# A change to a kernel

A Trainium2 kernel in Tile. Each change is traced through the code before it is run; then its result is given, and at the end why.

## The inputs

From the reference program:

~~~python
D_MODEL = 1024
BATCH = 1
SEQ = 512
DEPTH = 2
GRID_W = 64
CTX_LEN = 256
EPS = 1e-6
NEG_INF = -1e30
ROPE_THETA = 10000.0
Q_BLOCK = 128
DA_HEADS = 4
DA_HEAD_DIM = 64
DA_QK_WIDTH = DA_HEADS * 2 * DA_HEAD_DIM
DA_V_WIDTH = DA_HEADS * 2 * DA_HEAD_DIM
ROPE_AXIS = DA_HEAD_DIM // 2
ROPE_HALF = ROPE_AXIS // 2
SG_CHUNK = 128
SG_GROUPS = 4
SG_WIDTH = 512
SG_GROUP_DIM = SG_WIDTH // SG_GROUPS
NA_HEADS = 8
NA_HEAD_DIM = 64
NA_WIDTH = NA_HEADS * NA_HEAD_DIM
NA_ROWS_MAX = 8
NA_COLS = 16
N_BRANCH = 3
BRANCH_WIDTH = 512
OFF_KA = 0
OFF_VA = OFF_KA + DA_QK_WIDTH
OFF_KC = OFF_VA + DA_V_WIDTH
OFF_VC = OFF_KC + NA_WIDTH
KV_COLS = OFF_VC + NA_WIDTH
OFF_QA = KV_COLS
OFF_QC = OFF_QA + DA_QK_WIDTH
OFF_ZB = OFF_QC + NA_WIDTH
OFF_GATE = OFF_ZB + 2 * SG_WIDTH
IN_COLS = OFF_GATE + N_BRANCH * D_MODEL
N_GROUPS = 4
EXPERTS_PER_GROUP = 8
N_EXPERTS = N_GROUPS * EXPERTS_PER_GROUP
TOP_K = 2
D_EXPERT = 512
MOE_BLOCK = 128
~~~

The reference program's inputs, by name, type and shape:

~~~text
x: float32 [1, 512, 1024]
c: float32 [1, 1024]
ctx: float32 [1, 256, 1024]
c_ctx: float32 [1024]
w_ada: float32 [2, 1024, 6144]
b_ada: float32 [2, 6144]
g_norm_mix: float32 [2, 1024]
g_norm_ffn: float32 [2, 1024]
w_in: float32 [2, 1024, 7168]
da_lambda: float32 [2, 4, 64]
da_subln_g: float32 [2, 128]
sg_ln_g: float32 [2, 512]
sg_ln_b: float32 [2, 512]
sg_w: float32 [2, 4, 128, 128]
sg_b: float32 [2, 4, 128]
na_rpb: float32 [2, 8, 15, 31]
w_branch: float32 [2, 3, 512, 1024]
w_out: float32 [2, 1024, 1024]
moe_w_group: float32 [2, 1024, 4]
moe_b_group: float32 [2, 4]
moe_w_router: float32 [2, 1024, 32]
moe_b_router: float32 [2, 32]
moe_w_gate: float32 [2, 32, 1024, 512]
moe_w_up: float32 [2, 32, 1024, 512]
moe_w_down: float32 [2, 32, 512, 1024]
g_final: float32 [1024]
~~~

## The kernel

This version passes the check below. Parts that the changes do not touch are left out, as marked.

~~~python
import math
from contextlib import ExitStack
import numpy as np
import concourse.bass as bass
import concourse.tile as tile
from concourse import mybir
from concourse.bass import ds
from concourse._compat import with_exitstack
# ... lines 9 to 14 stand in the diff
AX = mybir.AxisListType
PSUM = bass.MemoryType.PSUM
DRAM = bass.MemoryType.DRAM
D = 1024
KC = 8
TL = 512
TC = 256
T0 = TL + TC
# ... lines 23 to 30 stand in the diff
    def __init__(self, lift=None, **rings):
        self.ops, self.rings, self.lift = [], rings, lift or {}
    def step(self, segs, fn, after=(), take=(), give=(), kind=None, turn=0):
        ways = segs if isinstance(segs, list) else [segs]
        self.ops.append((ways, fn, [x for x in after if x is not None], take, give, (kind, turn)))
        return len(self.ops) - 1
    def run(self):
        n = len(self.ops)
        weight, left, follow = [0.0] * n, [len(op[2]) for op in self.ops], [[] for _ in range(n)]
        for i in reversed(range(n)):
            weight[i] += min(sum(c + 0.2 for _, c in w) for w in self.ops[i][0])
            for j in self.ops[i][2]:
                follow[j].append(i)
                weight[j] = max(weight[j], weight[i])
        for i in range(n):
            kind, turn = self.ops[i][5]
            weight[i] += self.lift.get(kind, 0.0) + turn * self.lift.get("turn", 0.0)
# ... lines 48 to 50 left out
        while todo:
            ready = []
            for i in todo:
                ways, fn, after, take, give, kind = self.ops[i]
                t0 = max([0.0] + [end[j] + 0.15 for j in after])
                for r in take:
                    k = len(taken[r]) - self.rings[r]
                    if k >= 0:
                        t0 = max(t0, given.get((r, taken[r][k]), 1e9))
# ... lines 60 to 88 left out
            for j in follow[i]:
                left[j] -= 1
                if not left[j]:
                    todo.append(j)
        assert len(end) == n
@with_exitstack
def backbone(ctx: ExitStack, tc: tile.TileContext, a, out, dbg=None):
    nc = tc.nc
    dbg = dbg or {}
    V, S, G, PE, SP = nc.vector, nc.scalar, nc.gpsimd, nc.tensor, nc.sync
    const = ctx.enter_context(tc.tile_pool(name="const", bufs=1, reuse_waits="tile"))
    big = ctx.enter_context(tc.tile_pool(name="big", bufs=1, reuse_waits="tile"))
    dram = ctx.enter_context(tc.tile_pool(name="dram", bufs=1, space=DRAM))
    ctx.enter_context(tc.manual_schedule())
    def bt(slot, shape, dt, name):
        return big.tile(shape, dt, tag=f"b{slot}", name=name)
    jp = bt(4, [128, 128], F32, "jp")
    G.iota(jp, pattern=[[1, 128]], base=0, channel_multiplier=-1, allow_small_or_imprecise_dtypes=True)
    ident = const.tile([128, 128], F32, name="ident")
    V.tensor_scalar(ident, jp, 0.0, None, op0=ALU.is_equal)
    tri = const.tile([128, 128], BF, name="tri")
    V.tensor_scalar(tri, jp, 0.0, None, op0=ALU.is_gt)
    onesb = const.tile([128, 128], BF, name="onesb")
    V.memset(onesb, 1.0)
    epst = const.tile([128, 1], F32, name="epst")
    V.memset(epst, EPS)
    mhalf = const.tile([128, 1], F32, name="mhalf")
    V.memset(mhalf, -0.5)
    pidx = const.tile([128, 1], F32, name="pidx")
# ... lines 118 to 127 stand in the diff
    V.memset(cpad, 0.0)
    S.activation(cpad[:, :, 0:2], cvec, AF.Silu)
    vecs = const.tile([128, 4, KC], F32, name="vecs")
    SP.dma_start(vecs, a["gvec"])
    bada = const.tile([128, 2, 48], F32, name="bada")
    SP.dma_start(bada, a["b_ada"])
    gsub = const.tile([128, 2], F32, name="gsub")
    SP.dma_start(gsub, a["gsub"])
    lamv = bt(2, [128, 2, 4, 64], F32, "lamv")
    SP.dma_start(lamv, a["lam"].rearrange("(o l) f d -> o l f d", o=1).to_broadcast([128, 2, 4, 64]))
    rbias = const.tile([128, 2, 36], F32, name="rbias")
    SP.dma_start(rbias, a["rbias"].rearrange("(o l) e -> o l e", o=1).to_broadcast([128, 2, 36]))
    modT = [const.tile([128, 2, 48], F32, name=f"mod{l}") for l in range(2)]
    V.memset(modT[1], 0.0)
    nlam = const.tile([128, 2], F32, name="nlam")
    gpost = const.tile([128, 2], F32, name="gpost")
    lt = bt(3, [128, 2, 2, 64], F32, "lt")
    ls = const.tile([128, 2, 2], F32, name="ls")
    for l in range(2):
        li = 0.8 - 0.6 * math.exp(-0.3 * l)
        for i in range(2):
            V.tensor_mul(lt[:, l, i, :], lamv[:, l, 2 * i, :], lamv[:, l, 2 * i + 1, :])
        V.reduce_sum(ls[:, l, :], lt[:, l], axis=AX.X)
# ... lines 151 to 154 left out
    hnext = dram.tile([TL, D], F32, name="hnext")
# ... lines 156 to 160 left out
    yb = [dram.tile([2 * (T0, TL)[l], D], F32, name=f"yb{l}") for l in range(2)]
    def split(hi, lo, x, eng=None):
        S.copy(hi, x)
        (eng or V).tensor_sub(lo, x, hi.bitcast(F32))
    def rownorm(pool, x, o, more=None):
        if more is None:
            more = pool.tile([128, 3], F32, tag="rn", name="rn", bufs=4)
# ... lines 168 to 182 left out
    def row_bc(t, src, eng=None):
        (eng or SP).dma_start(t, src.rearrange("(o d) -> o d", o=1).to_broadcast([128, D]))
    SV, SH, SL = (0, 1), (2, 3), (4, 5)
    SIDE = (("left", "right"), ("right", "left"))
    def mixer(l, comb):
        last = l == 1
        TT = TL if last else T0
        NT = TT // 128
        st = ExitStack()
        wp = st.enter_context(tc.tile_pool(name=f"w{l}", bufs=3, side=SIDE[l][0], reuse_waits="tile"))
        pps = ExitStack()
        pp = pps.enter_context(tc.tile_pool(name=f"pp{l}", bufs=1, space=PSUM, reuse_waits="tile"))
        nms = ExitStack()
        nm = nms.enter_context(tc.tile_pool(name=f"nm{l}", bufs=1, side=SIDE[l][0], reuse_waits="tile"))
        nps = nms.enter_context(tc.tile_pool(name=f"np{l}", bufs=1, space=PSUM, reuse_waits="tile"))
        mod = modT[l]
        plan = []
# ... lines 200 to 216 left out
        raw, ready, at, pool2, gone = {}, {}, {"n": 0}, {}, set()
# ... lines 218 to 221 left out
        def pump(most=2):
# ... lines 223 to 227 left out
            for i, j in sorted(todo)[:most]:
                k = seq[i]
                src = a["w_" + k[0]][l, k[1]]
                raw[i] = wp.tile([128, KC, 256], F32, tag=f"wr{j}", name="wr", bufs=1)
                SP.dma_start(raw[i], src)
        def wsplit(i, most=2, way=0):
# ... lines 234 to 259 left out
        ns = 1 if last else 2
# ... lines 261 to 311 left out
            ps = nps.tile([128, 512], F32, tag="nt", name="nt", bufs=4)
# ... lines 313 to 324 left out
        def proj_w(w, sub, lo, n, tag="pj"):
# ... lines 326 to 391 left out
        def first_units(comb):
            wv = Weave(nt=4, t=4, pj=2)
            ps_, ts_, ws, pj = {}, {}, {}, {}
            loads, got = {}, {}
            def turn(nt, g):
                ps = ps_[nt, g] = nps.tile([128, 512], F32, tag="nt", name="nt", bufs=4)
# ... lines 398 to 416 left out
            def high(nt, g):
                t, hi, _ = part(nt, g)
                V.tensor_copy(hi, t)
            def low(nt, g, way):
                t, hi, lo = part(nt, g)
# ... lines 422 to 436 left out
            wait = {x: wv.step(((f"dma{i}", 2.0),), lambda: None, [i]) for x, i in loads.items()}
# ... lines 438 to 486 left out
        p1 = p1s.enter_context(tc.tile_pool(name=f"p1{l}", bufs=1, side="left", reuse_waits="tile"))
        T_pool = pps.enter_context(tc.tile_pool(name=f"tp{l}", bufs=1, space=PSUM, reuse_waits="tile"))
        s_pool = pps.enter_context(ExitStack())
        SP_ = {"da": s_pool.enter_context(tc.tile_pool(name=f"sp{l}", bufs=1, space=PSUM, reuse_waits="tile"))}
        Q = [p1.tile([128, 2, 2, TT], F32R, name="Q0")]
        p1.tile([128, TL], F32, tag="sc", name="sc", bufs=4)
        Q.append(p1.tile([128, 2, 2, TT], F32R, name="Q1"))
# ... lines 494 to 507 left out
        def one(eng, cost, fn, after=(), **kw):
            return wv.step(((eng, cost),), fn, after, **kw)
        def pick(ways, fn, after=(), **kw):
            return wv.step([((e, c),) for e, c in ways], lambda w=0: fn(ways[w][0]), after, **kw)
        eng_of = {A_: S, V_: V, G_: G}
        def copy(e, o, i):
            (S.copy if e == A_ else eng_of[e].tensor_copy)(o, i)
        held_e = [one("none", 0.0, lambda: None, take=("E",)) for _ in range(3)]
        cut, used = {}, {}
        def half(i, h):
            c = slice(4 * h, 4 * h + 4)
            return ready[i][0][:, c], ready[i][1][:, c], raw[i][:, c]
        def wcopy(i, h, e):
# ... lines 521 to 523 left out
            hi, _, x = half(i, h)
            copy(e, hi, x)
        def wsub(i, h, e):
            hi, lo, x = half(i, h)
# ... lines 528 to 531 left out
        def splits(i):
            got = [cut[i - 2][1][1] if i - 2 in cut else None]
            x = one("none", 0.0, lambda: None, got)
            got = one(f"dma{i}", 5.5 if got[0] is not None else 0.0, lambda: None, [x])
            cut[i] = []
            prev = cut[i - 1][1][1] if i - 1 in cut else None
            for h in range(2):
                x = pick(((A_, 0.95),), lambda e, h=h: wcopy(i, h, e), [got, prev] + (used.get(i - 2, []) if not h else []), kind='s')
                y = pick(((V_, 1.14), (G_, 2.3)), lambda e, h=h: wsub(i, h, e), [x, prev], kind='s')
                cut[i].append((x, y))
                prev = y
        def prod(i, nm, step_):
            def go(cost, chunks, what, after=()):
                box, x = {}, None
                n = KC // chunks
                for j in range(chunks):
                    k0 = j * n
# ... lines 549 to 559 left out
                    box["ps"] = pp.tile([128, 512], F32, tag="pj", name="pj", bufs=2)
# ... lines 561 to 568 left out
                    box["ps"] = pp.tile([128, 512], F32, tag="pj", name="pjx", bufs=2)
# ... lines 570 to 590 left out
        for nt in range(NT):
# ... lines 592 to 624 left out
            ps = box["ps"] = pp.tile([128, 512], F32, tag="pj", name="sgp", bufs=2)
# ... lines 626 to 652 left out
        def vdrain(nm, u, nt, box, e):
# ... lines 654 to 656 left out
        def values(i, nm):
# ... lines 658 to 660 left out
            for nt in range(6):
                box, f, x = go(2.56, 2, nt, sps if nm == "va" else ())
                x = pick(((A_, 0.26), (V_, 0.34)), lambda e, nt=nt, box=box: vdrain(nm, u, nt, box, e), after=
# ... lines 664 to 680 left out
        def pair(i, n):
# ... lines 682 to 769 left out
        before = {}
# ... lines 771 to 773 left out
        def da_unit(h, qb):
            lat = qb < 4
            nk = T0 if lat else TC
            k0 = 0 if lat else TL
# ... lines 778 to 807 left out
            def TE(i0, i1):
                tr = t["tr", i0] = T_pool.tile([128, 512], F32, tag="tr", name="tr", bufs=2)
# ... lines 810 to 886 left out
        def na_unit(hp, j, ob):
# ... lines 888 to 926 left out
            def TE(m):
                tr = t["tr", m] = T_pool.tile([128, 512], F32, tag="tr", name="tr", bufs=2)
# ... lines 929 to 934 left out
            def AV():
# ... lines 936 to 939 left out
                for b, (c, _, vts) in enumerate(blocks):
                    cc = c if lat else slice(b * 128, (b + 1) * 128)
# ... lines 942 to 992 left out
        def to_na():
            s_pool.close()
            SP_["na"] = s_pool.enter_context(tc.tile_pool(name=f"sn{l}", bufs=1, space=PSUM, reuse_waits="tile"))
# ... lines 996 to 1035 left out
        p2 = p2s.enter_context(tc.tile_pool(name=f"p2{l}", bufs=1, side="left", reuse_waits="tile"))
        pp = p2s.enter_context(tc.tile_pool(name=f"pq{l}", bufs=1, space=PSUM, reuse_waits="tile"))
        ad["jk"] = lambda s, d: p2.tile(s, d, tag="jk", name="jk", bufs=1)
        ad["mt"] = lambda s: p2.tile(s, F32, tag=f"mr{s[0]}", name="mr", bufs=1)
        ad["pt"] = lambda: pp.tile([128, 512], F32, tag="pg", name="mrp", bufs=4)
        mt = None
# ... lines 1042 to 1044 left out
                ps = pp.tile([128, 512], F32, tag="pg", name="pg", bufs=4)
# ... lines 1046 to 1066 left out
        def msplit(k):
            hi, lo, x = mh[k // 4][:, k % 4, :TT], ml[k // 4][:, k % 4, :TT], mt[:, k, :TT]
            S.copy(hi, x)
            (G if k in (2, 4, 6) else V).tensor_sub(lo, x, hi.bitcast(F32))
        for bi, i in enumerate((1, 0, 2)):
# ... lines 1072 to 1080 left out
            for cp in range(4):
# ... lines 1082 to 1088 left out
                bh = p2.tile([128, 4, 256], F32R, tag="bh", name="bh", bufs=2)
                bl = p2.tile([128, 4, 256], F32R, tag="bl", name="bl", bufs=2)
                split(bh, bl, br)
                for sub in range(2):
# ... lines 1093 to 1096 left out
                    if mt is None:
                        mt = p2.tile([128, KC, TT], F32, name="mt")
# ... lines 1099 to 1128 left out
        wo = ts.enter_context(tc.tile_pool(name=f"wo{l}", bufs=1, side="left", reuse_waits="tile"))
        pool2["p"] = wo
        rp = ts.enter_context(tc.tile_pool(name=f"r{l}", bufs=1, side="left", reuse_waits="tile"))
        rqs = ExitStack()
        rq = rqs.enter_context(tc.tile_pool(name=f"rq{l}", bufs=1, space=PSUM, reuse_waits="tile"))
        pp = ts.enter_context(tc.tile_pool(name=f"rps{l}", bufs=1, space=PSUM, reuse_waits="tile"))
        hs = [bt(i, [128, 3, D], F32, "hr") for i in SV]
        rw = rp.tile([128, KC, 36], F32, name="rw")
        route = Router(l, NT, rq)
# ... lines 1138 to 1143 left out
        for nt in range(NT):
# ... lines 1145 to 1153 left out
        def post(n, nt, ps):
# ... lines 1155 to 1157 left out
            st_ = st8[nt]
# ... lines 1159 to 1175 left out
        def turn_(nt):
            x = xnr.pop(nt)
            xt = xts[nt] = rp.tile([128, KC, 128], F32, tag="xt", name="xt", bufs=1)
            for g in range(2):
                tr = pp.tile([128, 512], F32, tag="tr", name="tr", bufs=2)
# ... lines 1181 to 1184 left out
        def logits(nt):
            xt = xts.pop(nt)
            for k in range(KC):
                PE.matmul(route.lps[:, nt, :], xt[:, k, :], rw[:, k, :], start=(k == 0), stop=(k == KC - 1))
        for n in range(2):
            w = outs(n) if n else wout
            def part(nt, ps, ks):
                c = slice(nt * 128, nt * 128 + 128)
                for k in ks:
# ... lines 1194 to 1197 left out
                    PE.matmul(ps, xk(mh, k, c), rl, start=False, stop=False)
                    PE.matmul(ps, xk(ml, k, c), rh, start=False, stop=(k == KC - 1))
            def pout():
                return pp.tile([128, 512], F32, tag="po", name="po", bufs=2)
            if n == 0:
                pss = [pout(), pout()]
                for ks in (range(KC - 1), (KC - 1,)):
                    for nt in range(2):
                        part(nt, pss[nt], ks)
            for nt in range(NT):
# ... lines 1208 to 1211 left out
                else:
                    ps = pout()
                    part(nt, ps, range(KC))
                if n and nt:
                    logits(nt - 1)
                post(n, nt, ps)
        turn_(NT - 1)
        logits(NT - 1)
        ts.close()
        st.close()
        route.stack = rqs
        return hs, route
    class Carve:
        def __init__(self, t):
# ... lines 1226 to 1232 stand in the diff
            v = v if dt == F32 else v.bitcast(dt)[:, :n]
            d = "abcd"[:len(shape) - 1]
            return v.rearrange(f"p ({' '.join(d)}) -> p {' '.join(d)}", **{x: y for x, y in zip(d, shape[1:])})
    class Router:
# ... lines 1237 to 1250 stand in the diff
            V.tensor_tensor(eq, x, self.bc(mx, n), op=ALU.is_equal)
            V.tensor_mul(eq, eq, self.dsc[:, None, :n].to_broadcast([128, N, n]))
            km = self.rp.tile([128, N], F32, name=nm + "k")
            V.reduce_max(km, eq, axis=AX.X)
            V.tensor_tensor(eq, eq, self.bc(km, n), op=ALU.is_equal)
            return eq
        @staticmethod
# ... lines 1258 to 1281 stand in the diff
            def t_(shape, nm, dt=F32):
                return rp.tile([128] + shape, dt, name=nm)
            self.dsc = t_([8], "dsc")
            V.tensor_scalar(self.dsc, io128[:, 0:8], -1.0, 8.0, op0=ALU.mult, op1=ALU.add)
            lg = t_([NT, 36], "lg")
            V.tensor_add(lg, self.lps, rbias[:, l:l + 1, :].to_broadcast([128, NT, 36]))
            glog = lg[:, :, 0:4]
            gmx = t_([NT], "gmx")
            V.reduce_max(gmx, glog, axis=AX.X)
            goh = self.first(glog, gmx, 4, "g")
            es4 = t_([NT, 4, 8], "es4")
            gb = goh.rearrange("p t (g o) -> p t g o", o=1).to_broadcast([128, NT, 4, 8])
            V.tensor_mul(es4, lg[:, :, 4:36].rearrange("p t (g e) -> p t g e", g=4), gb)
            es = t_([NT, 8], "es")
            V.tensor_reduce(es, es4.rearrange("p t g e -> p t e g"), axis=AX.X, op=ALU.add)
            tmx = []
            for k in range(2):
                mx = t_([NT], f"mx{k}")
                V.reduce_max(mx, es, axis=AX.X)
                oh = self.first(es, mx, 8, f"t{k}")
                if k == 0:
                    V.scalar_tensor_tensor(es, oh, NEG, es, op0=ALU.mult, op1=ALU.add)
                V.tensor_mul(self.OH[:, k].rearrange("p t (g e) -> p t g e", g=4), gb,
                             oh.rearrange("p t (o e) -> p t o e", o=1).to_broadcast([128, NT, 4, 8]))
                tmx.append(mx)
            OHs = t_([NT, NE], "ohs", BF)
            V.tensor_add(OHs, self.OH[:, 0], self.OH[:, 1])
            for nt in range(NT):
                for n2 in range(nt):
                    PE.matmul(self.pos_ps[:, nt, :], onesb, OHs[:, n2, :], start=(n2 == 0), stop=False)
# ... lines 1312 to 1327 stand in the diff
            dd = t_([NT], "dd")
            V.tensor_sub(dd, tmx[1], tmx[0])
            S.activation(dd, dd, AF.Exp)
            gw = t_([NT], "gw")
            V.reduce_sum(gw, ge, axis=AX.X)
            den = t_([NT], "den")
            V.scalar_tensor_tensor(den, dd, 1.0, gw, op0=ALU.add, op1=ALU.mult)
# ... lines 1335 to 1357 stand in the diff
            cur = 0
            for sft in (1, 2, 4, 8, 16):
                V.tensor_copy(end[:, 1 - cur, :sft], end[:, cur, :sft])
                V.tensor_add(end[:, 1 - cur, sft:], end[:, cur, sft:], end[:, cur, :NE - sft])
                cur = 1 - cur
            endc = end[:, cur]
            yield
            base = t_([NE], "base")
            V.tensor_sub(base, endc, ex)
            cmp = t_([nov, NE], "cmp")
            V.tensor_tensor(cmp, endc[:, None, :].to_broadcast([128, nov, NE]), bc(io128[:, 0:nov], NE), op=ALU.is_le)
# ... lines 1369 to 1561 stand in the diff
                SP.dma_start(nxt[u], a["w_in"][1, u])
        grow = p.tile([128, 2, D], F32, tag="ex", name="grow", bufs=2)
        for s in range((NT + 3) // 4):
            row_bc(grow[:, s, :], rows(l, 3)[s])
        if last:
            gfin = p.tile([128, D], F32, tag="ex", name="gfin", bufs=2)
# ... lines 1568 to 1585 stand in the diff
        def hrow(nt):
            return hs[nt // 3][:, nt % 3, :] if nt < 4 else hc[:, nt - 4, :]
        class Combine:
            def __init__(self):
                self.rn, self.dg, self.done = {}, {}, set()
                self.nxt = [] if last else nxt
            def load(self, nt):
                t = raw_tile("en" if nt in (3, 4) else "ew")
# ... lines 1594 to 1600 stand in the diff
                S.activation(y[:, 1, :], y[:, 1, :], AF.Copy, scale=route.topw[:, 1, nt:nt + 1])
            def add(self, nt):
                if nt not in self.done:
                    self.pre(nt)
                y = y2[nt]
                V.scalar_tensor_tensor(y[:, 0, :], y[:, 0, :], route.topw[:, 0, nt:nt + 1], y[:, 1, :],
                                       op0=ALU.mult, op1=ALU.add)
                V.tensor_mul(y[:, 0, :], y[:, 0, :], grow[:, nt // 4, :])
            def resid(self, nt, way):
                (V, G)[way].tensor_add(hrow(nt), hrow(nt), y2[nt][:, 0, :])
            def square(self, nt):
                self.rn[nt] = p.tile([128, 3], F32, tag="rn", name="rn", bufs=6)
                S.activation(y2[nt][:, 1, :], hrow(nt), AF.Square, accum_out=self.rn[nt][:, 0:1])
            def root(self, nt):
                self.rn[nt] = rownorm(None, None, None, self.rn[nt])
            def diag(self, nt):
                self.dg[nt] = y2[nt][:, 0, :128]
                V.tensor_scalar_mul(self.dg[nt], ident, self.rn[nt])
            def h(self, nt):
                return hrow(nt)
            def final(self, nt):
                y = y2[nt][:, 0, :]
                V.scalar_tensor_tensor(y, hrow(nt), self.rn[nt], gfin, op0=ALU.mult, op1=ALU.mult)
                SP.dma_start(out[nt * 128:(nt + 1) * 128, :], y)
# ... lines 1625 to 1634 left out
    for nt in range(4):
# ... lines 1636 to 1648 left out
def _units():
    ka, va, kc, vc, qa, qc, zb, gt = 0, 512, 1024, 1536, 2048, 2560, 3072, 4096
# ... lines 1651 to 1662 left out
def _rope():
    t = np.arange(512)
    row = (t // 64).astype(np.float32)
    col = (t % 64).astype(np.float32)
# ... lines 1667 to 1676 left out
def _na_index():
# ... lines 1678 to 1680 left out
    for qo, ko in (((0, 1), (0, 7, 1, 2)), ((2, 3), (1, 2, 3, 4)), ((6, 7), (0, 7, 5, 6))):
# ... lines 1682 to 1684 left out
        dr = k[None, :, 0] - q[:, None, 0] + 7
# ... lines 1686 to 1688 left out
def arrays(i):
# ... lines 1690 to 1712 left out
    dr, dc, ok = _na_index()
# ... lines 1714 to 1741 left out
~~~

## The check

Each version is built for the chip and then run in the instruction-level simulator with its race detector on. The run must end, and the outputs must be finite and agree with the reference within bounds. A version can fail by a data race, a semaphore race, a deadlock, NaN or inf, wrong values, a read of memory that it has not written, or a refusal by the build. The simulator fills memory that was never written with NaN and refuses most reads of bytes that still belong to an earlier tile. Tile gives a tile its slot at its first write; tiles of one tag take their slots in the order in which the code first writes them, while other ready work may be reordered; a deadlock over slots is found when the kernel is built.

## Change 1, to the kernel above

~~~diff
--- before.py
+++ after.py
@@ -9,6 +9,7 @@
 F32 = mybir.dt.float32
 F32R = mybir.dt.float32r
 BF = mybir.dt.bfloat16
+F16 = mybir.dt.float16
 I32 = mybir.dt.int32
 AF = mybir.ActivationFunctionType
 ALU = mybir.AluOpType
@@ -23,8 +24,11 @@
 EPS = 1e-6
 NEG = -1e30
 NE = 32
-C = 96
-NOV = (15, 10)
+C = 128
+SOLO = (8, 6)
+NST = 2
+NOV = (23, 15)
+FIRST = 262144.0
 OOB = 1.0e6
 SWAP = [i ^ 16 for i in range(32)]
 class Weave:
@@ -118,10 +122,19 @@
     G.iota(pidx, pattern=[[0, 1]], base=0, channel_multiplier=1, allow_small_or_imprecise_dtypes=True)
     io128 = const.tile([128, 128], F32, name="io128")
     G.iota(io128, pattern=[[1, 128]], base=0, channel_multiplier=0, allow_small_or_imprecise_dtypes=True)
-    num1 = const.tile([128, 2, 6], F32, name="num1")
-    G.iota(num1, pattern=[[1, 2], [2, 6]], base=1, channel_multiplier=0, allow_small_or_imprecise_dtypes=True)
-    num2 = const.tile([128, 2, 6], F32, name="num2")
-    G.iota(num2, pattern=[[0, 2], [1, 6]], base=1, channel_multiplier=0, allow_small_or_imprecise_dtypes=True)
+    tokn = []
+    for n in (T0 // 128, TL // 128):
+        tokn.append(const.tile([128, 2, n], F32, name=f"tokn{n}"))
+        G.iota(tokn[-1], pattern=[[n * 128, 2], [128, n]], base=1, channel_multiplier=1,
+               allow_small_or_imprecise_dtypes=True)
+    krow = const.tile([128, NE], F32, name="krow")
+    V.tensor_scalar(krow, io128[:, :NE], -1.0, float(NE - 1), op0=ALU.mult, op1=ALU.add)
+    V.tensor_scalar_mul(krow[:, :NST], krow[:, :NST], FIRST)
+    kcol = const.tile([128, 1], F32, name="kcol")
+    V.tensor_scalar(kcol, pidx, -1.0, float(NE - 1), op0=ALU.mult, op1=ALU.add)
+    V.tensor_scalar_mul(kcol[:NST], kcol[:NST], FIRST)
+    ecol = const.tile([128, 1], BF, name="ecol")
+    V.tensor_copy(ecol, pidx)
     cvec = const.tile([128, KC, 2], F32, name="cvec")
     SP.dma_start(cvec, a["cond"])
     cpad = bt(5, [128, KC, 32], F32, "cpad")
@@ -1226,7 +1239,7 @@
             self.t, self.o = t, 0
         def tile(self, shape, dt, name=None):
             n = int(np.prod(shape[1:]))
-            w = (n + 1) // 2 if dt == BF else n
+            w = (n + 1) // 2 if dt in (BF, F16) else n
             v = self.t[:shape[0], self.o:self.o + w]
             self.o += w
             assert self.o <= self.t.shape[1]
@@ -1237,14 +1250,21 @@
         def __init__(self, l, NT, rq):
             self.l, self.NT, self.rq = l, NT, rq
             self.lps = rq.tile([128, NT, 36], F32, tag="l", name="lps")
-            pi = rq.tile([128, (NT + 4) * NE], F32, name="pps").rearrange("p (t e) -> p t e", e=NE)
-            self.pos_ps, self.ips = pi[:, :NT + 1], pi[:, NT + 1:]
+            pi = rq.tile([128, (NT + 5) * NE], F32, name="pps").rearrange("p (t e) -> p t e", e=NE)
+            self.pos_ps, self.ips, self.rank_ps, self.erow_ps, self.cc = (
+                pi[:, :NT + 1], pi[:, NT + 1], pi[:, NT + 2], pi[:1, NT + 3], pi[:NE, NT + 4, 0:1])
             self.OH = const.tile([128, 2, 6, NE], BF, name="OH")[:, :, :NT, :]
             self.pk = const.tile([128, 2, 6], F32, name="pk")[:, :, :NT]
+            self.d = const.tile([128, 2, 6], F32, name="past")[:, :, :NT]
             self.cnt = const.tile([128, NE], F32, name="cnt")
+            self.rank = const.tile([128, NE], F32, name="rank")
+            self.eid = const.tile([1, NE], I32, name="eid")
             self.topw = const.tile([128, 2, 6], F32, name="topw")[:, :, :NT]
-            self.gi = const.tile([C, NE], I32, name="gi")
-            self.si = const.tile([C, NE], I32, name="si")
+            self.H = SOLO[l]
+            self.P = (NE - self.H) // 2
+            self.ns = self.H + self.P
+            self.gi = const.tile([C, SOLO[0] + (NE - SOLO[1]) // 2], I32, name="gi")[:, :self.ns]
+            self.si = const.tile([C, SOLO[0] + (NE - SOLO[1]) // 2], I32, name="si")[:, :self.ns]
         def first(self, x, mx, n, nm):
             N = self.NT
             eq = self.rp.tile([128, N, n], F32, name=nm + "e")
@@ -1258,24 +1278,21 @@
         def bc(x, n):
             N = x.shape[1]
             return x.rearrange("p (t o) -> p t o", o=1).to_broadcast([128, N, n])
-        def slots(self, rp, oh, pk, out):
-            NT, n = self.NT, oh.shape[3]
-            bo = rp.tile([128, 3, 2, NT, n], BF, name=f"bo{n}")
-            V.tensor_scalar(bo[:, 0], oh, pidx, None, op0=ALU.mult)
-            for j, c in ((1, num1), (2, num2)):
-                for k in range(2):
-                    V.tensor_mul(bo[:, j, k], oh[:, k], self.bc(c[:, k, :NT], n))
-                yield
-            pk = pk()
-            po = [rp.tile([128, NT, C], BF, name=f"po{n}{k}") for k in range(2)]
-            for k in range(2):
-                V.tensor_tensor(po[k], io128[:, None, :C].to_broadcast([128, NT, C]), self.bc(pk[:, k], C),
-                                op=ALU.is_equal)
-            yield
-            for k in range(2):
-                for nt in range(NT):
-                    PE.matmul(out[:C], po[k][:, nt, :], bo[:, :, k, nt, :], start=(k == 0 and nt == 0),
-                              stop=(k == 1 and nt == NT - 1))
+        def over(self, x, n):
+            return x.rearrange("p k (t o) -> p k t o", o=1).to_broadcast([128, 2, self.NT, n])
+        def along(self, n):
+            return io128[:, None, None, :n].to_broadcast([128, 2, self.NT, n])
+        def column(self, rp, col, n, nm):
+            oh = rp.tile([128, 2, self.NT, n], F16, name=nm)
+            V.tensor_tensor(oh, self.along(n), self.over(col, n), op=ALU.is_equal)
+            V.tensor_mul(oh, oh, self.over(tokn[self.l], n))
+            return oh
+        def fill(self, po, oh, out, n, pair=None):
+            up = [(out[:, :n], k, nt, slice(0, 128), slice(0, n)) for k in range(2) for nt in range(self.NT)]
+            low = [(out[64:128, pair[0]], k, nt, slice(0, 64), pair[1]) for _, k, nt, _, _ in up] if pair else []
+            parts = up[:1] + low + up[1:]
+            for i, (o, k, nt, sl, cl) in enumerate(parts):
+                PE.matmul(o, po[:, k, nt, sl], oh[:, k, nt, cl], start=(i == 0), stop=(i == len(parts) - 1))
         def choose(self):
             l, NT, bc = self.l, self.NT, self.bc
             self.rp = rp = Carve(bt(SL[1], [128, 3072], F32, "route"))
@@ -1312,16 +1329,37 @@
                 PE.matmul(self.pos_ps[:, nt, :], tri, OHs[:, nt, :], start=(nt == 0), stop=True)
             for nt in range(NT):
                 PE.matmul(self.pos_ps[:, NT, :], onesb, OHs[:, nt, :], start=(nt == 0), stop=(nt == NT - 1))
-            def pk():
-                tmp = t_([2, NT, NE], "tmp")
-                for k in range(2):
-                    V.tensor_mul(tmp[:, k], self.pos_ps[:, :NT], self.OH[:, k])
-                V.reduce_sum(self.pk, tmp, axis=AX.X)
-                return self.pk
-            for _ in self.slots(rp, self.OH, pk, self.ips):
-                pass
-            self.index(rp, self.ips, NE, self.gi, self.si)
+            for nt in range(NT):
+                PE.matmul(self.cc, OHs[:, nt, :], onesb[:, 0:1], start=(nt == 0), stop=(nt == NT - 1))
+            keyc, keyr, rk = t_([1], "keyc")[:NE], t_([NE], "keyr")[:NE], t_([1], "rk")[:NE]
+            V.scalar_tensor_tensor(keyc, self.cc, float(NE), kcol[:NE], op0=ALU.mult, op1=ALU.add)
+            V.scalar_tensor_tensor(keyr, self.pos_ps[:NE, NT, :], float(NE), krow[:NE], op0=ALU.mult, op1=ALU.add)
+            V.tensor_scalar(keyr, keyr, keyc, None, op0=ALU.is_gt)
+            V.reduce_sum(rk, keyr, axis=AX.X)
+            perm, dr = t_([NE], "perm", BF)[:NE], t_([NE], "dr", BF)[:NE]
+            V.tensor_scalar(dr, ident[:NE, :NE], rk, None, op0=ALU.mult)
+            V.tensor_scalar(perm, io128[:NE, :NE], rk, None, op0=ALU.is_equal)
+            PE.matmul(self.rank_ps, onesb[:NE, :], dr, start=True, stop=True)
+            PE.matmul(self.erow_ps, ecol[:NE, 0:1], perm, start=True, stop=True)
+            V.tensor_copy(self.eid, self.erow_ps)
+            tmp = t_([2, NT, NE], "tmp")
+            V.tensor_mul(tmp, self.OH, self.pos_ps[:, None, :NT, :].to_broadcast([128, 2, NT, NE]))
+            V.reduce_sum(self.pk, tmp, axis=AX.X)
+            po = t_([2, NT, C], "po", F16)
+            V.tensor_tensor(po, self.along(C), self.over(self.pk, C), op=ALU.is_equal)
+            r = t_([2, NT], "r")
+            V.tensor_mul(tmp, self.OH, self.rank_ps[:, None, None, :].to_broadcast([128, 2, NT, NE]))
+            V.reduce_sum(r, tmp, axis=AX.X)
+            v = t_([2, NT], "v")
+            V.tensor_scalar(v, r, float(self.H), -64.0, op0=ALU.is_lt, op1=ALU.mult)
+            V.tensor_add(self.d, self.pk, v)
+            V.tensor_scalar(v, self.d, 64.0, 99.0, op0=ALU.is_ge, op1=ALU.mult)
+            V.tensor_add(r, r, v)
+            oh = self.column(rp, r, NE, "oh")
+            self.fill(po, oh, self.ips, self.ns, (slice(self.H, self.ns), slice(self.ns, NE)))
+            self.index(rp, self.ips, self.ns, self.gi, self.si)
             V.tensor_copy(self.cnt, self.pos_ps[:, NT, :])
+            V.tensor_copy(self.rank, self.rank_ps)
             ge = t_([NT, 4], "ge")
             V.tensor_sub(ge, glog, bc(gmx, 4))
             S.activation(ge, ge, AF.Exp)
@@ -1335,23 +1373,26 @@
             V.reciprocal(self.topw[:, 0], den)
             V.tensor_mul(self.topw[:, 1], self.topw[:, 0], dd)
         def index(self, rp, ps, n, gi, si):
-            emp = rp.tile([C, n], F32, name=f"emp{n}")
-            V.tensor_scalar(emp, ps[:C, 2, :], 0.0, OOB, op0=ALU.is_equal, op1=ALU.mult)
-            num = rp.tile([C, 3, n], F32, name=f"num{n}")
-            V.tensor_copy(num, ps[:C])
-            V.scalar_tensor_tensor(emp, num[:, 0, :], -128.0, emp, op0=ALU.add, op1=ALU.add)
-            V.scalar_tensor_tensor(gi, num[:, 2, :], 128.0, emp, op0=ALU.mult, op1=ALU.add)
-            V.scalar_tensor_tensor(si, num[:, 1, :], 128.0, emp, op0=ALU.mult, op1=ALU.add)
+            ps = ps[:, :n]
+            emp, num = rp.tile([C, n], F32, name=f"emp{n}"), rp.tile([C, n], F32, name=f"num{n}")
+            V.tensor_scalar(emp, ps, 0.0, OOB, op0=ALU.is_equal, op1=ALU.mult)
+            V.scalar_tensor_tensor(num, ps, -1.0, emp, op0=ALU.add, op1=ALU.add)
+            V.tensor_scalar(emp, ps, self.NT * 128 + 0.5, -128.0 * self.NT, op0=ALU.is_gt, op1=ALU.mult)
+            V.tensor_add(gi, num, emp)
+            V.tensor_copy(si, num)
         def further(self, rp):
             l, NT, bc = self.l, self.NT, self.bc
             nov = NOV[l]
             cnt = self.cnt
+            most = -(-(NT * 128 - 64) // C)
             def t_(shape, nm, dt=F32):
                 return rp.tile([128] + shape, dt, name=nm)
-            ex = t_([NE], "ex")
-            V.tensor_scalar(ex, cnt, float(C), None, op0=ALU.is_gt)
-            for i in range(2, -(-NT * 128 // C)):
-                V.scalar_tensor_tensor(ex, cnt, float(C * i), ex, op0=ALU.is_gt, op1=ALU.add)
+            past, ex = t_([NE], "past"), t_([NE], "ex")
+            V.tensor_scalar(past, self.rank, float(self.H), -64.0, op0=ALU.is_lt, op1=ALU.mult)
+            V.scalar_tensor_tensor(past, cnt, -64.0, past, op0=ALU.add, op1=ALU.add)
+            V.tensor_scalar(ex, past, 0.0, None, op0=ALU.is_gt)
+            for i in range(1, most):
+                V.scalar_tensor_tensor(ex, past, float(C * i), ex, op0=ALU.is_gt, op1=ALU.add)
             yield
             end = t_([2, NE], "end")
             V.tensor_copy(end[:, 0], ex)
@@ -1369,193 +1410,198 @@
             ebf = t_([nov], "ebf")
             V.reduce_sum(ebf, cmp, axis=AX.X)
             V.tensor_scalar_min(ebf, ebf, float(NE - 1))
-            self.ebi = const.tile([128, 15], I32, name="ebi")[:, :nov]
+            self.ebi = const.tile([128, NOV[0]], I32, name="ebi")[:, :nov]
             V.tensor_copy(self.ebi, ebf)
             self.novi = const.tile([128, 1], I32, name="novi")
             V.tensor_copy(self.novi, endc[:, NE - 1:NE])
             yield
-            ips = self.rq.tile([128, 3, nov], F32, tag="l", name="ips2")
-            tmp = t_([NT, NE], "tmp2")
-            pk = self.pk
-            bk = t_([2, NT], "bk")
-            for k in range(2):
-                V.tensor_mul(tmp, self.OH[:, k], base[:, None, :].to_broadcast([128, NT, NE]))
-                V.reduce_sum(bk[:, k], tmp, axis=AX.X)
+            ips = self.rq.tile([128, nov], F32, tag="l", name="ips2")
+            tmp, bk, qk, d = t_([2, NT, NE], "tmp2"), t_([2, NT], "bk"), t_([2, NT], "qk"), self.d
+            V.tensor_mul(tmp, self.OH, base[:, None, None, :].to_broadcast([128, 2, NT, NE]))
+            V.reduce_sum(bk, tmp, axis=AX.X)
             yield
-            qk = t_([2, NT], "qk")
-            V.tensor_scalar(qk, pk, float(C), None, op0=ALU.is_ge)
-            for i in range(2, -(-NT * 128 // C)):
-                V.scalar_tensor_tensor(qk, pk, float(C * i), qk, op0=ALU.is_ge, op1=ALU.add)
-            V.scalar_tensor_tensor(pk, qk, float(-C), pk, op0=ALU.mult, op1=ALU.add)
+            V.tensor_scalar_add(d, d, -64.0)
+            V.tensor_scalar(qk, d, 0.0, None, op0=ALU.is_ge)
+            for i in range(1, most):
+                V.scalar_tensor_tensor(qk, d, float(C * i), qk, op0=ALU.is_ge, op1=ALU.add)
+            V.scalar_tensor_tensor(d, qk, float(-C), d, op0=ALU.mult, op1=ALU.add)
+            V.tensor_scalar_add(d, d, float(C))
             yield
             V.tensor_add(bk, bk, qk)
-            V.tensor_scalar(qk, qk, 0.0, float(nov + 1), op0=ALU.is_equal, op1=ALU.mult)
+            V.tensor_scalar(qk, qk, 0.0, 99.0, op0=ALU.is_equal, op1=ALU.mult)
             V.scalar_tensor_tensor(bk, bk, -1.0, qk, op0=ALU.add, op1=ALU.subtract)
-            oh = t_([2, NT, nov], "ov")
-            for k in range(2):
-                V.tensor_tensor(oh[:, k], io128[:, None, 0:nov].to_broadcast([128, NT, nov]), bc(bk[:, k], nov),
-                                op=ALU.is_equal)
+            oh = self.column(rp, bk, nov, "ov")
             yield
-            yield from self.slots(rp, oh, lambda: pk, ips)
+            po = t_([2, NT, C], "po2", F16)
+            V.tensor_tensor(po, self.along(C), self.over(d, C), op=ALU.is_equal)
             yield
-            self.gv = const.tile([C, 15], I32, name="gv")[:, :nov]
-            self.sv = const.tile([C, 15], I32, name="sv")[:, :nov]
+            self.fill(po, oh, ips, nov)
+            yield
+            self.gv = const.tile([C, NOV[0]], I32, name="gv")[:, :nov]
+            self.sv = const.tile([C, NOV[0]], I32, name="sv")[:, :nov]
             self.index(rp, ips, nov, self.gv, self.sv)
     def moe(l, hs, route):
         last = l == 1
         TT = TL if last else T0
         NT = TT // 128
         gi, si = route.gi, route.si
-        NRAW, LA = 7, 3
+        RP, RE = 7, 8
+        NRAW = RP + RE
         ms, es_ = ExitStack(), ExitStack()
         p = ms.enter_context(tc.tile_pool(name=f"m{l}", bufs=1, side=SIDE[l][0], reuse_waits="tile"))
         ep = es_.enter_context(tc.tile_pool(name=f"e{l}", bufs=1, side=SIDE[l][1], reuse_waits="tile"))
-        fp = es_.enter_context(tc.tile_pool(name=f"f{l}", bufs=1, side=SIDE[l][1], reuse_waits="tile"))
         pp = es_.enter_context(tc.tile_pool(name=f"eps{l}", bufs=1, space=PSUM, reuse_waits="tile"))
         wview = [a[n][l].rearrange("e (p k) f -> e p k f", p=128) for n in ("w_gate", "w_up", "w_down")]
         KK = (8, 8, 4)
+        H, P, ns = route.H, route.P, route.ns
         def raw_tile(tag):
-            return p.tile([128, 2048], F32, tag=tag, name=tag, bufs=NRAW - 4 if tag == "ew" else 2)
+            return p.tile([128, 2048], F32, tag=tag, name=tag, bufs=RP - 4 if tag == "ew" else 2)
+        def ring(i):
+            if i < RP:
+                return raw_tile("ew" if i < RP - 4 else "en" if i < RP - 2 else "ex")
+            return ep.tile([128, 2048], F32, tag="er", name="er", bufs=RE)
         class Stream:
-            def __init__(self, units, dyn):
-                self.units, self.dyn = units, dyn
-                self.nraw = NRAW - 4 if dyn else NRAW
-                self.raw, self.par = {}, {}
-                self.nl = self.ns = self.nu = 0
+            def __init__(self, units, regs=None):
+                self.units, self.regs = units, regs
+                self.room = NRAW if regs is None else RE
+                self.raw = {}
+                self.nl = self.nu = 0
+            def expert(self, x):
+                if self.regs is not None:
+                    return ds(self.regs[x], 1)
+                if x < NST:
+                    return slice(x, x + 1)
+                if x not in places:
+                    places[x] = SP.value_load(route.eid[0:1, x:x + 1], min_val=0, max_val=NE - 1)
+                return ds(places[x], 1)
             def loads(self, upto):
                 while self.nl < min(upto, len(self.units)):
-                    e, mat, half = self.units[self.nl]
+                    x, mat, half = self.units[self.nl]
                     kk = KK[mat] // 2
-                    i = 0 if self.dyn else self.nl % NRAW
-                    t = raw_tile("ew" if i < NRAW - 4 else "en" if i < NRAW - 2 else "ex")
-                    src = wview[mat][ds(e, 1) if self.dyn else slice(e, e + 1), :, half * kk:(half + 1) * kk, :]
+                    t = ring(self.nl % NRAW if self.regs is None else RP)
+                    src = wview[mat][self.expert(x), :, half * kk:(half + 1) * kk, :]
                     SP.dma_start(t.rearrange("p (k f) -> p k f", k=kk), src.rearrange("o p k f -> (o p) k f"))
-                    self.raw[self.nl] = (t, kk)
+                    self.raw[self.nl] = t.rearrange("p (k f) -> p k f", k=kk)
                     self.nl += 1
-            def splits(self, upto, eng=None):
-                while self.ns < min(upto, len(self.units)):
-                    self.loads(self.ns + 1)
-                    t, kk = self.raw.pop(self.ns)
-                    h = ep.tile([128, 2048], F32R, tag="eh", name="eh", bufs=LA + 1)
-                    lo = ep.tile([128, 2048], F32R, tag="el", name="el", bufs=LA + 1)
-                    S.copy(h, t)
-                    (eng or V).tensor_sub(lo, t, h.bitcast(F32))
-                    self.par[self.ns] = (h.rearrange("p (k f) -> p k f", k=kk), lo.rearrange("p (k f) -> p k f", k=kk))
-                    self.ns += 1
-                    self.loads(self.ns + self.nraw)
             def get(self, *want):
                 i = self.nu
-                assert self.units[i][1:] == want
+                assert self.units[i] == want, (self.units[i], want)
                 self.nu += 1
-                self.splits(i + 1)
-                w = self.par.pop(i)
-                return w
+                self.loads(i + 1)
+                return self.raw.pop(i)
             def ahead(self):
-                self.splits(self.nu + LA)
-        def order(es):
-            r = []
-            for x, e in enumerate(es):
-                r += [(e, 0, 0), (e, 1, 0), (e, 0, 1), (e, 1, 1)]
-                if x:
-                    r += [(es[x - 1], 2, 0), (es[x - 1], 2, 1)]
-            return r + [(es[-1], 2, 0), (es[-1], 2, 1)]
+                self.loads(self.nu + self.room)
+        def members(j):
+            return (j,) if j < H else (j, j + P)
+        def order(steps):
+            def downs(m):
+                return [(x, 2, half) for half in range(2) for x in m]
+            r, prev = [], ()
+            for m in steps:
+                r += [(x, mat, half) for half in range(2) for mat in range(2) for x in m]
+                r += downs(prev)
+                prev = m
+            return r + downs(prev)
+        plan = list(range(NST))
+        solo, pair = list(range(NST, H)), list(range(H, ns))
+        for i in range(len(pair)):
+            plan.append(pair[i])
+            if (i + 1) * len(solo) // len(pair) > i * len(solo) // len(pair):
+                plan.append(solo[(i + 1) * len(solo) // len(pair) - 1])
+        assert sorted(plan) == list(range(ns))
+        places = {}
         b0, b1 = [bt(i, [128, 3072], F32, "mx") for i in SH]
-        xg = [b0[:C, i * D:(i + 1) * D] for i in range(2)]
-        yo_ = [b0[:C, 2 * D:3 * D], b1[:C, 0:D]]
-        sl_ = [b1[:C, D + i * 512:D + i * 512 + 512] for i in range(2)]
-        hd_ = [b1[:C, 2 * D + i * 512:2 * D + i * 512 + 512] for i in range(2)]
-        st_ = Stream(order(list(range(NE))), False)
-        st_.loads(NRAW)
-        st_.splits(1)
-        st_.splits(3, G)
-        route.choose()
-        bh, bl = [bt(i, [128, 3072], F32R, "mt") for i in SL]
-        xth, xtl = [[b[:, i * D:i * D + KC * C].rearrange("p (a b) -> p a b", a=KC) for i in range(2)] for b in (bh, bl)]
-        hth, htl = [[b[:, 2 * D + i * 512:2 * D + i * 512 + 4 * C].rearrange("p (a b) -> p a b", a=4) for i in range(2)]
-                    for b in (bh, bl)]
-        tn = {"x": 0, "h": 0}
+        xg = [b0[:, i * D:(i + 1) * D] for i in range(2)]
+        yo_ = [b0[:, 2 * D:3 * D], b1[:, 0:D]]
+        sl_ = [b1[:, D + i * 512:D + i * 512 + 512] for i in range(2)]
+        hd_ = [b1[:, 2 * D + i * 512:2 * D + i * 512 + 512] for i in range(2)]
         for x in xg:
             G.memset(x, 0.0)
+        st_ = Stream(order([members(j) for j in plan]))
+        st_.loads(6 * NST - 2)
+        route.choose()
+        st_.loads(NRAW)
+        bh = bt(SL[0], [128, 3072], F32, "mt")
+        xt_ = [bh[:, i * D:i * D + D].rearrange("p (a b) -> p a b", a=KC) for i in range(2)]
+        ht_ = [bh[:, 2 * D + i * 512:2 * D + i * 512 + 512].rearrange("p (a b) -> p a b", a=4) for i in range(2)]
+        tn = {"x": 0, "h": 0}
+        HALVES = (slice(0, 64), slice(64, 128))
         def gather(t, idx):
             G.indirect_dma_start(out=t, out_offset=None, in_=xs[l],
                                  in_offset=bass.IndirectOffsetOnAxis(ap=idx, axis=0),
                                  bounds_check=TT - 1, oob_is_err=False)
         def xpose(t):
-            hi, lo = xth[tn["x"] % 2], xtl[tn["x"] % 2]
+            xt = xt_[tn["x"] % 2]
             tn["x"] += 1
             for g in range(2):
                 tr = pp.tile([128, 512], F32, tag="tr", name="tr", bufs=2)
                 for i in range(4):
-                    PE.transpose(tr[:, i * C:(i + 1) * C], t[:, 4 * g + i::8], ident[:C, :C])
-                s = slice(4 * g, 4 * g + 4)
-                split(hi[:, s].rearrange("p a b -> p (a b)"), lo[:, s].rearrange("p a b -> p (a b)"), tr[:, :4 * C])
-            return hi, lo
-        def gateup(x, st_, i, mid=None):
-            hi, lo = x
+                    PE.transpose(tr[:, i * C:(i + 1) * C], t[:, 4 * g + i::8], ident)
+                (V.tensor_copy, S.copy)[g](xt[:, 4 * g:4 * g + 4].rearrange("p a b -> p (a b)"), tr)
+            return xt
+        def product(ps, lt, ws, k0, n, kk, c=slice(None)):
+            for k in range(n):
+                for i, w in enumerate(ws):
+                    r = slice(None) if len(ws) == 1 else HALVES[i]
+                    pos = {} if len(ws) == 1 else {"tile_position": (0, 64 * i)}
+                    PE.matmul(ps[r], lt[:, k0 + k, r], w[:, k, c], start=(k0 + k == 0), stop=(k0 + k == kk - 1), **pos)
+        def gateup(x, st_, m, i, mid=None):
             pg = pp.tile([128, 512], F32, tag="g", name="pg", bufs=1)
             pu = pp.tile([128, 512], F32, tag="u", name="pu", bufs=1)
             for half in range(2):
                 for mat, ps in ((0, pg), (1, pu)):
-                    w = st_.get(mat, half)
-                    for k in range(4):
-                        kc = 4 * half + k
-                        PE.matmul(ps[:C], hi[:, kc, :], w[0][:, k, :], start=(kc == 0), stop=False)
-                        PE.matmul(ps[:C], hi[:, kc, :], w[1][:, k, :], start=False, stop=False)
-                        PE.matmul(ps[:C], lo[:, kc, :], w[0][:, k, :], start=False, stop=(kc == 7))
+                    product(ps, x, [st_.get(y, mat, half) for y in m], 4 * half, 4, KC)
                     st_.ahead()
                 if half == 0 and mid is not None:
                     mid()
             sl, hd = sl_[i % 2], hd_[i % 2]
-            S.activation(sl, pg[:C], AF.Silu)
-            V.tensor_mul(hd, sl, pu[:C])
+            S.activation(sl, pg, AF.Silu)
+            V.tensor_mul(hd, sl, pu)
             return hd
         def hpose(hd):
             tr = pp.tile([128, 512], F32, tag="tr", name="trh", bufs=2)
             for i in range(4):
-                PE.transpose(tr[:, i * C:(i + 1) * C], hd[:, i::4], ident[:C, :C])
-            hi, lo = hth[tn["h"] % 2], htl[tn["h"] % 2]
+                PE.transpose(tr[:, i * C:(i + 1) * C], hd[:, i::4], ident)
+            ht = ht_[tn["h"] % 2]
             tn["h"] += 1
-            split(hi.rearrange("p a b -> p (a b)"), lo.rearrange("p a b -> p (a b)"), tr[:, :4 * C])
-            return hi, lo
-        def down(hh, st_, i, idx):
-            hi, lo = hh
+            V.tensor_copy(ht.rearrange("p a b -> p (a b)"), tr)
+            return ht
+        def down(ht, st_, m, i, idx):
             pd = pp.tile([128, 1024], F32, tag="d", name="pd", bufs=1)
             for half in range(2):
-                w = st_.get(2, half)
+                ws = [st_.get(y, 2, half) for y in m]
                 for o in range(2):
                     c = slice(o * 512, o * 512 + 512)
-                    for k in range(2):
-                        f = 2 * half + k
-                        PE.matmul(pd[:C, c], hi[:, f, :], w[0][:, k, c], start=(f == 0), stop=False)
-                        PE.matmul(pd[:C, c], hi[:, f, :], w[1][:, k, c], start=False, stop=False)
-                        PE.matmul(pd[:C, c], lo[:, f, :], w[0][:, k, c], start=False, stop=(f == 3))
+                    product(pd[:, c], ht, ws, 2 * half, 2, 4, c)
                 st_.ahead()
             y = yo_[i % 2]
-            for o in range(2):
-                c = slice(o * 512, o * 512 + 512)
-                S.copy(y[:, c], pd[:C, c])
+            S.copy(y[:, :512], pd[:, :512])
+            V.tensor_copy(y[:, 512:], pd[:, 512:])
             G.indirect_dma_start(out=yb[l], out_offset=bass.IndirectOffsetOnAxis(ap=idx, axis=0), in_=y,
                                  in_offset=None, bounds_check=2 * TT - 1, oob_is_err=False)
         gather(xg[0], gi[:, 0:1])
         x = xpose(xg[0])
-        gather(xg[1], gi[:, 1:2])
+        gather(xg[1], gi[:, plan[1]:plan[1] + 1])
         hd = None
-        more = route.further(fp)
-        for e in range(NE):
+        more = route.further(Carve(bt(SL[1], [128, 3072], F32, "route2")))
+        for i, j in enumerate(plan):
             box = {}
             def mid():
-                if e:
+                if i:
                     box["hh"] = hpose(hd)
-            nhd = gateup(x, st_, e, mid)
-            if e + 1 < NE:
-                x = xpose(xg[(e + 1) % 2])
-                if e + 2 < NE:
-                    gather(xg[e % 2], gi[:, e + 2:e + 3])
-            if e:
-                down(box["hh"], st_, e - 1, si[:, e - 1:e])
+            nhd = gateup(x, st_, members(j), i, mid)
+            if i + 1 < ns:
+                x = xpose(xg[(i + 1) % 2])
+                if i + 2 < ns:
+                    n = plan[i + 2]
+                    gather(xg[i % 2], gi[:, n:n + 1])
+            if i:
+                n = plan[i - 1]
+                down(box["hh"], st_, members(n), i - 1, si[:, n:n + 1])
             hd = nhd
-            if e >= 1:
+            if i >= 1:
                 next(more, None)
+        assert next(more, 0) == 0
         if not last:
             nxt = [raw_tile("en").rearrange("p (k c) -> p k c", k=KC) for _ in range(2)]
             for u in range(2):
@@ -1568,18 +1614,18 @@
             row_bc(gfin, a["g_final"])
         else:
             hc = p.tile([128, 2, D], F32, tag="ex", name="hc", bufs=2)
-        down(hpose(hd), st_, NE - 1, si[:, NE - 1:NE])
+        n = plan[-1]
+        down(hpose(hd), st_, members(n), ns - 1, si[:, n:n + 1])
         nb = nc.values_load(route.novi[0:1, 0:1], min_val=0, max_val=NOV[l])
         with tc.For_i(0, nb, 1) as b:
             er = SP.value_load(route.ebi[0:1, ds(b, 1)], min_val=0, max_val=NE - 1)
-            ii = fp.tile([C, 2], I32, name="ii")
+            ii = ep.tile([C, 2], I32, name="ii")
             V.tensor_copy(ii[:, 0:1], route.gv[:, ds(b, 1)])
             V.tensor_copy(ii[:, 1:2], route.sv[:, ds(b, 1)])
             gather(xg[0], ii[:, 0:1])
-            s1 = Stream(order([er]), True)
-            s1.loads(s1.nraw)
-            s1.splits(LA)
-            down(hpose(gateup(xpose(xg[0]), s1, 0)), s1, 0, ii[:, 1:2])
+            s1 = Stream(order([(0,)]), [er])
+            s1.loads(s1.room)
+            down(hpose(gateup(xpose(xg[0]), s1, (0,), 0)), s1, (0,), 0, ii[:, 1:2])
         es_.close()
         route.stack.close()
         y2 = {}
@@ -1594,7 +1640,7 @@
                 y2[nt] = t.rearrange("p (k d) -> p k d", k=2)
                 if nt == 4:
                     SP.dma_start(hc, hctx.rearrange("(k p) d -> p k d", k=2))
-                SP.dma_start(y2[nt], yb[l][2 * nt * 128:2 * (nt + 1) * 128, :].rearrange("(k p) d -> p k d", k=2))
+                SP.dma_start(y2[nt], yb[l].rearrange("(k n p) d -> n p k d", k=2, p=128)[nt])
             def pre(self, nt):
                 y = y2[nt]
                 self.done.add(nt)
~~~

### Trace

1. Hunks in order.
   - Constants: C 96→128, SOLO, NST, NOV (23,15), FIRST; new const tiles tokn6, tokn4, krow, kcol, ecol.
   - Carve: F16 at half width.
   - Router: "pps" grows to (NT+5)*32 floats and gains rank, expert row and cc regions; new const past, rank, eid; gi/si 21 wide.
   - slots becomes column and fill; choose ranks the experts; index is rewritten; further works from d.
   - moe: fp pool and eh/el rings removed, ring "er" of 8 added, plain F32 matmuls, pairs of experts in partition halves, route2 carved from b5.
   - Combine: yb rows are read as (k n p).

2. Ranking. cnt is at most 768, so cnt*32+31 stays below 262144. Keys of experts 0 and 1 are 31*262144=8126464 and 30*262144=7864320 plus at most 24576, below 2^24, so exact. The gap of 262144 exceeds 24576, so they rank 0 and 1, which is what `if x < NST: return slice(x, x + 1)` needs. The other keys differ by the 31-e term, so ranks are a permutation. `rank_ps` = ones[32,128]ᵀ·diag(rk) gives the rank per column; `erow_ps` = ecolᵀ·perm gives the expert per rank. Both are at most 31, exact in bf16.

3. Do the groups in one bank disturb each other? The bank holds 11*32*4=1408 B. Groups pos, cc, rank, erow and ips each finish before the next starts. The Trainium skill's PSUM page says `first_mm` clears bits over the bank and quadrants, not data. The late `V.tensor_copy(self.cnt, self.pos_ps[:, NT, :])` therefore reads intact counts. Each vector instruction has one PSUM input: `self.cc` with kcol, OH with pos_ps, OH with rank_ps.

4. fill, l=0: H=8, P=12, ns=20. First part: out[:, :20], start=True, 128 partitions, so all four quadrants have bits set on columns 0..19. Then 12 low parts go to out[64:128, 8:20] with po columns 0..63 and oh columns 20..31. Is a low write an overwrite that a later one loses? The bits there are already set by part 0, so it adds; later up parts add too. An up part for ranks 8..19 has positions below 64, since `d>=64` pushes r by 99, so rows 64..127 of those columns receive only the partner. For l=1: ns=19, low columns 6:19 from 19:32, 13 each. Both shapes match.
   The low call names no tile position; its output starts at 64 with 64 rows, a legal column tile. How the builder derives the position is not printed.

5. Numbers. tokn = 1+k*768+128*nt+p, at most 1536, exact in F16 (below 2048). One token occupies a slot, so the sum is exact. index: si=value-1, gi=value-1 minus 768 when the value exceeds 768.5. Empty gives OOB-1, beyond both bounds. Scatter row k*TT+token matches `"(k n p) d -> n p k d"` with [nt]. That access closes correctly for NT 4 as well.

6. Carve space. choose at NT=6: 716 up to OHs, 34 keys, 32 perm and dr, 384 tmp, 768 po, 24 r and v, 192 oh, 40 index, about 42 more: about 2232 of 3072. further: 160+736+23+384+24+138+768+46=2279. Both fit. route2 shares b5 with route; its first write is the first `next(more)` at i=1, after choose was issued, and values needed later (`d`, `rank`, `cnt`, `OH`) are const tiles.

7. further. past is cnt-128 for solo and cnt-64 for paired. most=ceil(704/128)=6, thresholds 0..640, enough for 704. Overflow token: d-64=d0, qk=floor(d0/128)+1, d=d0 mod 128, block base+qk-1. Others get -99 and match nothing. Is NOV large enough? Two assigned slots per token give 1536; paired overflows need 65 each, at most 23; for l=1, 1024/65 gives 15. Solo overflows need 129, so mixing only lowers the count. Yields: 8, hence 9 nexts; the loop gives 19 and 18. `assert next(more, 0) == 0` holds.

8. Plan and stream. l=0: pairs 8..19 with a solo after every second one, solos 2..7, all 20 present. l=1: pairs 6..18, four solos, 19. `loads(10)`: step 0 has 4 units, step 1 has 4 plus 2 downs, exactly the static experts, so no eid read precedes choose. `get(y, mat, half)` is called in the order half, mat, member; downs half, member, after the next step's gates; order builds the same sequence.

9. Ring deadlock? 15 buffers: ew 3, en 2, ex 2, er 8. `ahead` loads up to nu+15 after the products that read nu-1 are issued, so the reused slot's readers precede. Before the final down, "en" and "ex" are taken by nxt and grow while the last downs are unread. Total units 192 for either layer; both plans end with a solo, unread are 190 and 191, modulo 15 = 10 and 11, both "er". No slot cycle there. In the dynamic loop six units go into eight er slots.

10. Matmuls. Pair: ps[0:64] and ps[64:128] at positions (0,0) and (0,64), K=128. The starts are interleaved, but the halves are different quadrants, so each clears only its own bits. Column tiles may share a bank on disjoint partitions. pd covers two banks, one per o. Every row of pg, pu and pd is written in both cases. PSUM: tr 2, g, u, d 2, plus rq 2 = 8 banks.

11. Buffers. xg alternates: step i reads xg[i%2], xpose of step i+1 precedes the gather for i+2 into xg[i%2]. Both xg are zeroed, so skipped rows are finite. xt 2*1024 plus ht 2*512 = 3072 exactly. Raw rings are 15*8=120 KiB, against 56+64 before, and fp is gone. Const grows by a few hundred bytes; totals for the mixer phase cannot be formed from the printed lines.

12. SP registers: `places` holds up to 30 values, but a value's uses span about two steps of units, so few are live. The allocator is not printed. Layer 1's eid, rank and past reuse const slots after layer 0's readers.

13. Weighing: no line traced gives a wrong value, race or cycle. The riskiest new access is the low write out[64:128], closed by the first part setting bits over columns 0..ns-1 and by `parts = up[:1] + low + up[1:]`. Residual risk is a builder refusal over tile position, registers or mixer space. The forecast is a pass.

Verdict before the run: it passes the check (chance of passing: 77 in 100).

### Result

The version passed the check. It also gave the right result on a Trainium2 chip.

## Why change 1 passed

A near version read memory that it had not written, or went out of bounds:

~~~text
RuntimeError: Attempt to read data for sbuf tensor eid_7437 (id: 596) accessed memory that's uninitialized
~~~

From that version to this one:

~~~diff
--- before.py
+++ after.py
@@ -130,8 +130,8 @@
     krow = const.tile([128, NE], F32, name="krow")
     V.tensor_scalar(krow, io128[:, :NE], -1.0, float(NE - 1), op0=ALU.mult, op1=ALU.add)
-    V.tensor_scalar_add(krow[:, :NST], krow[:, :NST], FIRST)
+    V.tensor_scalar_mul(krow[:, :NST], krow[:, :NST], FIRST)
     kcol = const.tile([128, 1], F32, name="kcol")
     V.tensor_scalar(kcol, pidx, -1.0, float(NE - 1), op0=ALU.mult, op1=ALU.add)
-    V.tensor_scalar_add(kcol[:NST], kcol[:NST], FIRST)
+    V.tensor_scalar_mul(kcol[:NST], kcol[:NST], FIRST)
     ecol = const.tile([128, 1], BF, name="ecol")
     V.tensor_copy(ecol, pidx)
@@ -1289,13 +1289,9 @@
             return oh
         def fill(self, po, oh, out, n, pair=None):
-            parts = [(out[:, :n], slice(0, 128), slice(0, n))]
-            if pair:
-                parts.append((out[64:128, pair[0]], slice(0, 64), pair[1]))
-            i, m = 0, len(parts) * 2 * self.NT
-            for o, sl, cl in parts:
-                for k in range(2):
-                    for nt in range(self.NT):
-                        PE.matmul(o, po[:, k, nt, sl], oh[:, k, nt, cl], start=(i == 0), stop=(i == m - 1))
-                        i += 1
+            up = [(out[:, :n], k, nt, slice(0, 128), slice(0, n)) for k in range(2) for nt in range(self.NT)]
+            low = [(out[64:128, pair[0]], k, nt, slice(0, 64), pair[1]) for _, k, nt, _, _ in up] if pair else []
+            parts = up[:1] + low + up[1:]
+            for i, (o, k, nt, sl, cl) in enumerate(parts):
+                PE.matmul(o, po[:, k, nt, sl], oh[:, k, nt, cl], start=(i == 0), stop=(i == len(parts) - 1))
         def choose(self):
             l, NT, bc = self.l, self.NT, self.bc
@@ -1523,5 +1519,5 @@
             G.memset(x, 0.0)
         st_ = Stream(order([members(j) for j in plan]))
-        st_.loads(6 * NST)
+        st_.loads(6 * NST - 2)
         route.choose()
         st_.loads(NRAW)
~~~

The easiest break is an expert number read before it exists. `Stream.expert` takes a plain slice for `x < NST`. For any other x it issues `SP.value_load(route.eid[0:1, x:x + 1]`, and `eid` is written only inside `route.choose()` by `V.tensor_copy(self.eid, self.erow_ps)`.

The preload runs before `choose`. In `order`, step 0 gives 4 units of x=0, and step 1 gives 4 units of x=1 plus 2 downs of x=0: 10 units. The third step is the pair led by `H`: (8, 20) in layer 0, (6, 19) in layer 1. `st_.loads(6 * NST - 2)` loads exactly 10, so all sources are static slices.

The near version's `st_.loads(6 * NST)` loads 12. Units 11 and 12 belong to both pair members, so two value loads read `eid` before its first writer. The message names that tensor, `eid_7437`, as uninitialized. The printed message does not give the layer; layer 0 is likely.

The deciding rule, from the message and the stated check, is that a `value_load` may not read unwritten bytes of an SBUF tile. A static slice is right only if ranks 0 and 1 are experts 0 and 1, which the `FIRST` multiplication secures: 7864320 exceeds the key of every expert from 2 to 31, and the gap of 262144 between the keys of experts 0 and 1 exceeds the largest count term, 24576. The near version's additive form of that key is not run on its own.

The trace in hindsight. The forecast was right. Step 8 decided it: it counted 4, then 4 plus 2, and noted "no eid read precedes choose", the very line in which the near version failed. Step 2 supplied the other half, that ranks 0 and 1 are the static experts. Recounted and found to hold: keys, carve totals 2232 and 2279, 8 yields, 192 units, 8 PSUM banks. The closing step ranked the low write in `fill` as riskiest instead of the preload. The result settles the doubts left open over tile position, SP registers and mixer-phase space, which rested on unprinted lines or the allocator.

To carry over. When a load's address comes from an on-chip table, count the units of every preload issued before the table's writer, and check that each takes the static branch and that the table's order really agrees with that branch.
